# A change to a kernel

A Trainium2 kernel in Tile for eight cores. Each change is traced through the code before it is run; then its result is given, and at the end why.

## The inputs

From the reference program:

~~~python
D_MODEL = 1024
BATCH = 1
SEQ = 256
DEPTH = 2
PLE_DIM = 256
FOX_HEADS = 8
FOX_HEAD_DIM = 64
FOX_WIDTH = FOX_HEADS * FOX_HEAD_DIM
Q_BLOCK = 128
POOL_WINDOWS = (2, 4, 8, 16)
POOL_GROUPS = 4
POOL_GROUP_DIM = 128
POOL_WIDTH = POOL_GROUPS * POOL_GROUP_DIM
GDN_HEADS = 4
GDN_HEAD_DIM = 128
GDN_WIDTH = GDN_HEADS * GDN_HEAD_DIM
GDN_CONV = 4
GDN_CHUNK = 64
N_BRANCHES = 3
IN_SPLITS = (3 * FOX_WIDTH, FOX_HEADS, POOL_WIDTH, 3 * GDN_WIDTH, GDN_HEADS, GDN_HEADS, GDN_WIDTH, N_BRANCHES * D_MODEL)
IN_WIDTH = sum(IN_SPLITS)
PEER_HEADS = 8
PEER_KEYS = 128
PEER_N_EXPERTS = PEER_KEYS * PEER_KEYS
PEER_QUERY_DIM = 256
PEER_HALF = PEER_QUERY_DIM // 2
PEER_TOPK = 16
PEER_TOKEN_BLOCK = 128
DEEPNORM_ALPHA = (2 * DEPTH) ** 0.25
DEEPNORM_BETA = (8 * DEPTH) ** -0.25
LN_EPS = 1e-5
RMS_EPS = 1e-6
L2_EPS = 1e-6
kernel_name = "hybrid_fox_pool_gdn_peer_deepnorm"
~~~

The reference program's inputs, by name, type and shape, before any split over the cores:

~~~text
x: bfloat16 [1, 256, 1024]
p: bfloat16 [2, 1, 256, 256]
w_in: bfloat16 [2, 1024, 7184]
fox_fb: bfloat16 [2, 8]
pool_w: bfloat16 [2, 4, 128, 128]
pool_scale: bfloat16 [2, 512]
gdn_conv: bfloat16 [2, 4, 1, 1536]
gdn_a_log: bfloat16 [2, 4]
gdn_dt_bias: bfloat16 [2, 4]
gdn_norm: bfloat16 [2, 128]
w_branch: bfloat16 [2, 3, 512, 1024]
w_out: bfloat16 [2, 1024, 1024]
ln1_g: bfloat16 [2, 1024]
ln1_b: bfloat16 [2, 1024]
peer_wq: bfloat16 [2, 1024, 2048]
peer_k1: bfloat16 [2, 8, 128, 128]
peer_k2: bfloat16 [2, 8, 128, 128]
peer_u: bfloat16 [2, 16384, 1024]
peer_v: bfloat16 [2, 16384, 1024]
ple_gate: bfloat16 [2, 1024, 1024]
ple_proj: bfloat16 [2, 256, 1024]
ln2_g: bfloat16 [2, 1024]
ln2_b: bfloat16 [2, 1024]
~~~

## The kernel

This version passes the check below. Parts that the changes do not touch are left out, as marked.

~~~python
from contextlib import ExitStack
import ml_dtypes
import numpy as np
import concourse.bass as bass
from concourse import mybir
BF = mybir.dt.bfloat16
F32 = mybir.dt.float32
U32 = mybir.dt.uint32
A = mybir.AluOpType
AF = mybir.ActivationFunctionType
AXX = mybir.AxisListType.X
ALL = ("core_a", "core_b", "hbm")
PAIR = ("core_a", "core_b")
GROUPS = [list(range(8))]
NL = 2
ALPHA = 4 ** 0.25
NEG = -1e30
def input_shard_spec():
    return {
        "fox_fb": (None, ALL),
        "pool_w": (None, PAIR, None, "hbm"),
        "pool_scale": (None, ALL),
# ... lines 23 to 42 left out
    mats = [
        (p == f) * 1.0,
        np.where(f <= p, 0.0, NEG),
        np.where(f >= p, 0.0, NEG),
        (p <= f) * 1.0,
    ]
    for lev in range(7):
# ... lines 50 to 52 left out
    mats = np.stack(mats, axis=1)
# ... lines 54 to 66 left out
def kernel(tc, ins, outs):
    nc = tc.nc
    V, S, G, T, SP = nc.vector, nc.scalar, nc.gpsimd, nc.tensor, nc.sync
    out = outs[0]
    mats_d, band_d, icnt_d = const_tables()
    mats_d = nc.inline_tensor(mats_d, name="c_mats")
    band_d = nc.inline_tensor(band_d, name="c_band")
    icnt_d = nc.inline_tensor(icnt_d, name="c_icnt")
    with ExitStack() as es:
        cst = es.enter_context(tc.sbuf_pool(name="cst", bufs=1))
        wp = es.enter_context(tc.sbuf_pool(name="wp", bufs=1))
        up = es.enter_context(tc.sbuf_pool(name="up", bufs=16))
        vp = es.enter_context(tc.sbuf_pool(name="vp", bufs=10))
        sp_ = es.enter_context(tc.sbuf_pool(name="stg", bufs=6))
        ap_ = es.enter_context(tc.sbuf_pool(name="act", bufs=1))
        psum = {
            "g": es.enter_context(tc.psum_pool(name="pg", bufs=4)),
            "p": es.enter_context(tc.psum_pool(name="pp", bufs=2)),
            "t": es.enter_context(tc.psum_pool(name="pt", bufs=2)),
        }
        def sb(shape, dt, name, pool=None, **k):
            return (pool or ap_).tile(shape, dt, name=name, tag=k.pop("tag", name), **k)
        def ps(shape, dt=F32, tag="p"):
            return psum[tag].tile(shape, dt, name="ps_" + tag, tag=tag)
        def exchange(dst, src, **pat):
            with tc.collective(replica_groups=GROUPS, shared_outs=[dst], sems=1) as cc:
                (recv,) = cc.sems
                inc = cc.remote_dma_broadcast_einops(dst, src, remote_sem=recv, **pat)
                cc.wait_inc(recv, inc, acquire=[dst])
        bulk = []
        gate = []
        def load(dst, src, pace=4):
            ins_ = SP.dma_start(out=dst, in_=src)
            ins_ = getattr(ins_, "ins", ins_)
            info = mybir.DependencyInfo(mybir.DependencyClass.Sync, mybir.DependencyReason.DATA)
            if gate:
                tc.add_manual_dep(ins_, gate[-1].name, info, reason="start of a bulk load")
            if len(bulk) >= pace:
                tc.add_manual_dep(ins_, bulk[-pace].name, info, reason="pace of bulk loads")
            bulk.append(ins_)
        junk = sb([128, 1], F32, "junk", cst)
        zero1 = sb([128, 1], F32, "zero1", cst)
        V.memset(zero1[:], 0.0)
        def preload(func):
            S.activation(junk[:], zero1[:], func)
        def warm(n):
            p = ps([128, 512], tag="t")
            for _ in range(n):
                T.matmul(p[:], lhsT=wz[:, 0:128], rhs=wz[:], start=True, stop=True)
        AG = dict(repeat="R p f -> S p R f")
# ... lines 117 to 122 left out
        mats = sb([128, 11, 128], BF, "mats", cst)
        S.dma_start(out=mats[:, 0:4, :], in_=mats_d[:, 0:4, :])
        ident, fmask, dmask, tri = (mats[:, i, :] for i in range(4))
# ... lines 126 to 131 left out
        def load_w_in(l):
            def cols(dst, c0, n):
                load(dst, w_in[l, :, bass.ds(c0, n)].rearrange("(k p) c -> p k c", p=128), 2 if l else 6)
            wfba = sb([128, 8, 3], BF, f"wfba{l}", wp)
            wg = sb([128, 8, 448], BF, f"wg{l}", wp, tag="wg")
            wf = sb([128, 8, 192], BF, f"wf{l}", wp, tag="wf")
            wpl = sb([128, 8, 128], BF, f"wpl{l}", wp, tag="wpl")
            wgt = sb([128, 8, 384], BF, f"wgt{l}", wp, tag="wgt")
            cols(wfba[:, :, 2:3], h + 3596, 1)
            cols(wfba[:, :, 1:2], h + 3592, 1)
            cols(wfba[:, :, 0:1], pid + 1536, 1)
            cols(wg[:, :, 0:128], h * 128 + 2568, 128)
            if l == 0:
                cv = ins["gdn_conv"]
                def cvrow(dst, c0, n):
                    SP.dma_start(out=dst, in_=cv[:, :, 0, bass.ds(c0, n)].rearrange("l j c -> (l j) c"))
                cvrow(prow[0:8, :], h * 128 + 512, 128)
                cvrow(prow[8:16, :], h * 128, 128)
                cvrow(prow[16:24, 0:64], pid * 64 + 1024, 64)
                cvrow(prow[16:24, 64:128], h * 128 - (pid % 2) * 64 + 1088, 64)
                for i, n in enumerate(("fox_fb", "gdn_a_log", "gdn_dt_bias")):
                    S.dma_start(out=prs[:, i, :], in_=ins[n][:, 0:1].rearrange("l o -> o l").partition_broadcast(128))
            cols(wg[:, :, 128:256], h * 128 + 2056, 128)
            cols(wg[:, :, 256:320], pid * 64 + 3080, 64)
            cols(wg[:, :, 320:384], h * 256 - pid * 64 + 3144, 64)
            if l == 0:
                S.dma_start(out=mats[:, 4:11, :], in_=mats_d[:, 4:11, :])
                for i, n in enumerate(("ln1_g", "ln1_b", "ln2_g", "ln2_b")):
                    SP.dma_start(out=prowb[2 * i : 2 * i + 2, :], in_=ins[n][:, :])
                SP.dma_start(out=prowb[8:10, 0:64], in_=ins["gdn_norm"][:, :])
                SP.dma_start(out=prowb[10:12, 64:128], in_=ins["pool_scale"][:, :])
            for i in range(3):
                cols(wf[:, :, i * 64 : i * 64 + 64], pid * 64 + 512 * i, 64)
            cols(wg[:, :, 384:448], pid * 64 + 3600, 64)
            cols(wpl[:], h * 128 + 1544, 128)
            for i in range(3):
                cols(wgt[:, :, i * 128 : i * 128 + 128], pid * 128 + 4112 + 1024 * i, 128)
            return wfba, wg, wf, wpl, wgt
        w0 = load_w_in(0)
        xo = sb([128, 2, 128], BF, "xo")
        SP.dma_start(out=xo[:], in_=ins["x"][0, :, bass.ds(pid * 128, 128)].rearrange("(b p) c -> p b c", p=128))
        band = sb([128, 2, 256], BF, "band", cst)
        SP.dma_start(out=band[:], in_=band_d[bass.ds((pid // 2) * 256, 256), :].rearrange("(b p) c -> p b c", p=128))
        icnt = sb([128, 256], F32, "icnt", cst)
        SP.dma_start(out=icnt[64:128, :], in_=icnt_d[bass.ds((pid // 2) * 64, 64), :])
# ... lines 177 to 183 left out
        identf = sb([128, 128], F32, "identf", cst)
        V.tensor_copy(identf[:], ident)
        nhalf = sb([128, 2], F32, "nhalf", cst)
        G.memset(nhalf[:], -0.5)
        phalf = sb([128, 2], F32, "phalf", cst)
        G.memset(phalf[:], 0.5)
        hT = sb([128, 8, 256], BF, "hT", tag="hT0")
        for i in range(2):
            p = ps([128, 4, 2, 128], BF, "t")
            for k in range(4):
                for b in range(2):
                    T.transpose(p[:, k, b, :], xn[:, b, (4 * i + k) * 128 : (4 * i + k + 1) * 128], ident)
            (S.copy if i else V.tensor_copy)(hT[:, 4 * i : 4 * i + 4, :], p[:].rearrange("p k b c -> p k (b c)"))
        psc = sb([128, NL, 3], F32, "psc", cst)
        V.tensor_copy(psc[:], prs[:].rearrange("p i l -> p l i"))
        nfb = sb([128, NL], F32, "nfb", cst)
        V.tensor_scalar(nfb[:], psc[:, :, 0], -1.0, None, op0=A.mult)
        nea = sb([128, NL], F32, "nea", cst)
        S.activation(nea[:], psc[:, :, 1], AF.Exp)
        V.tensor_scalar(nea[:], nea[:], -1.0, None, op0=A.mult)
        prm = sb([128, 24], F32, "prm", cst)
        pprm = ps([128, 24], BF, "g")
        T.transpose(pprm[:], prow[:], ident[0:24, 0:24])
        V.tensor_copy(prm[:], pprm[:])
        def make_diag(l, eng):
            dg = sb([128, 12, 128], BF, "dg")
            eng.tensor_tensor(
                dg[:].rearrange("p (c j) f -> p c j f", c=3),
                ident.unsqueeze(1).unsqueeze(1).to_broadcast([128, 3, 4, 128]),
                prm[:].rearrange("p (c l j) -> p l c j", c=3, l=2)[:, l].unsqueeze(3).to_broadcast([128, 3, 4, 128]),
                op=A.mult,
            )
            return dg
# ... lines 217 to 223 left out
        def late_setup():
            pprm = ps([128, 12], BF, "t")
            T.transpose(pprm[:], prowb[:], ident[0:12, 0:12])
            V.tensor_copy(prmb[:], pprm[:])
            V.tensor_scalar(zn[:], prmb[:, 8:10], 0.5, None, op0=A.mult)
            V.tensor_scalar(ah[:], xo[:], ALPHA, None, op0=A.mult)
        def load_rest_a(l):
            w = {}
            w["wbA"] = sb([128, 8, 128], BF, f"wbA{l}", wp, tag="wbA")
            w["wbB"] = sb([64, 8, 128], BF, f"wbB{l}", wp, tag="wbB")
            wb = ins["w_branch"]
            for n in range(3):
                dst = w["wbB"][:] if n == 2 else w["wbA"][n * 64 : n * 64 + 64]
                load(dst, wb[l, n].rearrange("(r p) c -> p r c", p=64))
            w["wpw"] = sb([128, 64], BF, f"wpw{l}", wp, tag="wpw")
            load(w["wpw"][:], ins["pool_w"][l, 0])
            w["kk"] = sb([128, 2, 128], BF, f"kk{l}", wp, tag="kk")
            load(w["kk"][:, 0], ins["peer_k1"][l, 0])
            load(w["kk"][:, 1], ins["peer_k2"][l, 0])
            w["plp"] = sb([128, 2, 128], BF, f"plp{l}", wp, tag="plp")
            load(w["plp"][:], ins["ple_proj"][l].rearrange("(k p) c -> p k c", p=128))
            w["pin"] = sb([128, 2, 256], BF, f"pin{l}", wp, tag="pin")
            load(w["pin"][:], ins["p"][l, 0].rearrange("(b p) c -> p b c", p=128))
            w["wo"] = sb([128, 8, 128], BF, f"wo{l}", wp, tag="wo")
            load(w["wo"][:], ins["w_out"][l].rearrange("(k p) c -> p k c", p=128))
            return w
        def load_rest_b(l, w):
            w["wq"] = sb([128, 8, 256], BF, f"wq{l}", wp, tag="wq")
            load(w["wq"][:], ins["peer_wq"][l].rearrange("(k p) c -> p k c", p=128))
            w["plg"] = sb([128, 8, 128], BF, f"plg{l}", wp, tag="plg")
            load(w["plg"][:], ins["ple_gate"][l].rearrange("(k p) c -> p k c", p=128))
            return w
        def load_u(l):
            us = []
            for j in range(16):
                u = sb([128, 1024], BF, f"u{l}_{j}", sp_, tag="ustg")
                load(u[:], ins["peer_u"][l, j * 128 : (j + 1) * 128, :])
                us.append(u)
            return us
        def load_v(l):
            vs = []
            for j in range(16):
                v = sb([128, 1024], BF, f"v{l}_{j}", *((sp_,) if j < 6 else (vp,)), tag="ustg" if j < 6 else "v")
                load(v[:], ins["peer_v"][l, j * 128 : (j + 1) * 128, :])
                vs.append(v)
            return vs
        def small(name, n=2, dt=F32):
            return sb([128, n], dt, name)
        def mixer(l, hT, ah, wts, dg, rest):
            wfba, wg, wf, wpl, wgt = wts
            L = {"rest": rest, "us": us0}
            def proj(dst, w, c0, n, ks=range(8)):
                for k in ks:
                    T.matmul(dst, lhsT=w[:, k, c0 : c0 + n], rhs=hT[:, k, :], start=k == 0, stop=k == 7)
            def blk(b):
                return slice(b * 128, b * 128 + 128)
            def fill_gen():
# ... lines 281 to 364 left out
                for n in range(3):
# ... lines 366 to 378 left out
                    pg = ps([128, 256])
                    proj(pg[:], wgt, n * 128, 128, range(4))
                    yield
                    proj(pg[:], wgt, n * 128, 128, range(4, 8))
                    S.activation(thg[:, n, :], pg[:], AF.Tanh, scale=0.5)
                    yield
                L["uts"] = []
                for j in range(16):
                    if j == 3:
                        pg = prep_peer(l, L["rest"], L)
                        next(pg, None)
                        yield
                    if j == 5:
# ... lines 392 to 399 left out
            fg = fill_gen()
            def fill(n):
                for _ in range(n):
                    if next(fg, "end") == "end":
                        break
# ... lines 405 to 409 left out
            thg = sb([128, 3, 256], F32, "thg")
            xp = sb([128, 3, 260], BF, "xp")
            G.memset(xp[:, :, 0:3], 0.0)
            pf = ps([128, 2, 3], tag="g")
            for b in range(2):
                for k in range(8):
                    T.matmul(pf[:, b, :], lhsT=hT[:, k, blk(b)], rhs=wfba[:, k, :], start=k == 0, stop=k == 7)
            X = sb([128, 2, 2], F32, "spx")
            V.tensor_scalar(X[:, 1, :], pf[:, :, 2], psc[:, l, 2:3], None, op0=A.add)
            V.tensor_scalar(X[:, 0, :], pf[:, :, 0], -1.0, nfb[:, l : l + 1], op0=A.mult, op1=A.add)
            Xa = sb([128, 2, 2], F32, "spa")
            V.scalar_tensor_tensor(Xa[:], X[:], -1.0, X[:], op0=A.mult, op1=A.max)
            S.activation(Xa[:], Xa[:], AF.Exp, scale=-1.0)
            eb = small("eb")
            S.activation(eb[:], pf[:, :, 1], AF.Exp, scale=-1.0)
            S.activation(Xa[:], Xa[:], AF.Ln, bias=1.0)
            preload(AF.Tanh)
            spv = sb([128, 2, 2], F32, "spv")
            V.scalar_tensor_tensor(spv[:], X[:], 0.0, Xa[:], op0=A.max, op1=A.add)
            gsf = sb([128, 2, 2], F32, "gsf")
            V.tensor_scalar(gsf[:, 1, :], spv[:, 1, :], nea[:, l : l + 1], None, op0=A.mult)
            V.tensor_scalar(gsf[:, 0, :], spv[:, 0, :], 8.0, None, op0=A.mult)
            ghl = sb([128, 2, 2, 2], BF, "ghl")
            V.tensor_copy(ghl[:, 0], gsf[:])
            V.tensor_tensor(ghl[:, 1], gsf[:], ghl[:, 0], op=A.subtract)
            def gcol(dst, kind, mat, b, start=False, stop=False):
                for i in range(2):
                    T.matmul(dst, lhsT=ghl[:, i, kind, b : b + 1].to_broadcast([128, 128]), rhs=mat, start=start and i == 0, stop=stop and i == 1)
            beta = small("beta")
            V.tensor_scalar(beta[:], eb[:], 1.0, None, op0=A.add)
            V.reciprocal(beta[:], beta[:])
            kq = sb([128, 2, 256], BF, "kq")
            for i in range(2):
                pk = ps([128, 256], tag="g")
                proj(pk[:], wg, 128 * i, 128)
                xc = (S.copy if i else V.tensor_copy)(xp[:, i, 3:259], pk[:])
            if l:
                gate.append(getattr(xc, "ins", xc))
                L["us"] = load_u(l)
                load_rest_b(l, L["rest"])
            def conv(i):
                pc = ps([128, 256], tag="g")
                for j in range(4):
                    T.matmul(pc[:], lhsT=dg[:, 4 * i + j, :], rhs=xp[:, i, j : j + 256], start=j == 0, stop=j == 3)
                th = sb([128, 256], F32, f"thk{i}")
                S.activation(th[:], pc[:], AF.Tanh, scale=0.5)
                V.scalar_tensor_tensor(kq[:, i, :], th[:], 1.0, pc[:], op0=A.add, op1=A.mult)
# ... lines 457 to 471 left out
            dec = sb([128, 3, 128], F32, "dec")
# ... lines 473 to 486 left out
            ss = small("ss")
            V.reciprocal(ss[:], sk[:])
            V.tensor_tensor(ss[:], ss[:], beta[:], op=A.mult)
            hs = small("hs")
            G.tensor_tensor(hs[:], sk[:], phalf[:], op=A.pow)
            G.tensor_scalar(hs[:], hs[:], 0.5, None, op0=A.mult)
            fill(2)
            Lp = sb([128, 3, 128], BF, "Lp")
            V.scalar_tensor_tensor(Lp[:, 0:2, :], pKK[:, 0:2, :], ss[:, 0:1], dec[:, 0:2, :], op0=A.mult, op1=A.mult)
            V.scalar_tensor_tensor(Lp[:, 2, :], pKK[:, 2, :], ss[:, 1:2], dec[:, 2, :], op0=A.mult, op1=A.mult)
            BT = sb([128, 7, 2, 128], BF, "BT", tag="d4")
            Ld = Lp[:, 0:3:2, :]
            for lev in range(7):
                (V if lev < 2 else G).tensor_tensor(BT[:, lev], Ld, mats[:, 4 + lev, :].unsqueeze(1).to_broadcast([128, 2, 128]), op=A.mult)
            X2 = [sb([128, 2, 128], BF, f"Tx{b}", tag=f"Tx{b}0") for b in range(2)]
            for b in range(2):
                V.tensor_tensor(X2[b][:, 1], ident, BT[:, 0, b, :], op=A.subtract)
            for b in range(2):
                pB = ps([128, 128], tag="g")
                T.matmul(pB[:], lhsT=BT[:, 0, b, :], rhs=ident, start=True, stop=True)
                V.tensor_tensor(X2[b][:, 0], ident, pB[:], op=A.subtract)
            G.tensor_tensor(kqs[:, 1], kq[:, 1], kq[:, 1], op=A.mult)
            fill(1)
            pKQ = ps([128, 3, 128])
            T.matmul(pKQ[:, 0:2, :].rearrange("p a b -> p (a b)"), lhsT=kq[:, 0, blk(0)], rhs=kq[:, 1, :], start=True, stop=True)
            T.matmul(pKQ[:, 2, :], lhsT=kq[:, 0, blk(1)], rhs=kq[:, 1, blk(1)], start=True, stop=True)
            Ap = sb([128, 3, 128], BF, "Ap")
            V.scalar_tensor_tensor(Ap[:, 0:2, :], pKQ[:, 0:2, :], ss[:, 0:1], dec[:, 0:2, :], op0=A.mult, op1=A.mult)
            V.scalar_tensor_tensor(Ap[:, 2, :], pKQ[:, 2, :], ss[:, 1:2], dec[:, 2, :], op0=A.mult, op1=A.mult)
            for lev in range(1, 7):
                P1s = []
                for b in range(2):
                    p1 = ps([128, 128], tag="g")
                    T.matmul(p1[:], lhsT=BT[:, lev, b, :], rhs=X2[b][:, 0, :], start=True, stop=True)
                    P1 = sb([128, 128], BF, f"P1{b}")
                    S.copy(P1[:], p1[:])
                    P1s.append(P1)
                fill(1)
                for b in range(2):
                    P1 = P1s[b]
                    p2 = ps([128, 2, 128], tag="g")
                    Xn = sb([128, 2, 128], BF, f"Tx{b}", tag=f"Tx{b}{lev % 2}")
                    T.matmul(p2[:, 1, :], lhsT=P1[:], rhs=X2[b][:, 1, :], start=True, stop=True)
                    if lev < 6:
                        T.matmul(p2[:, 0, :], lhsT=X2[b][:, 1, :], rhs=P1[:], start=True, stop=True)
                        V.tensor_tensor(Xn[:], X2[b][:], p2[:], op=A.subtract)
                    else:
                        V.tensor_tensor(Xn[:, 1], X2[b][:, 1], p2[:, 1], op=A.subtract)
                    X2[b] = Xn
                fill(1)
            wv = sb([128, 2, 128], BF, "wv")
            pw = ps([128, 128], tag="g")
            T.matmul(pw[:], lhsT=X2[0][:, 1, :], rhs=r[:, 0, :], start=True, stop=True)
            V.tensor_copy(wv[:, 0, :], pw[:])
            psq = ps([128, 2], tag="g")
            for b in range(2):
                T.matmul(psq[:, b : b + 1], lhsT=kqs[:, 1, blk(b)], rhs=onesb[:], start=True, stop=True)
            cq = small("cq")
            V.tensor_scalar(cq[:], psq[:], 4e-6, 1.28e-4, op0=A.add, op1=A.mult)
# ... lines 546 to 548 left out
            T.matmul(pm[:], lhsT=Lp[:, 1, :], rhs=wv[:, 0, :], start=True, stop=True)
            r2 = sb([128, 128], BF, "r2")
            V.tensor_tensor(r2[:], r[:, 1, :], pm[:], op=A.subtract)
            T.matmul(po[:, 0, :], lhsT=Ap[:, 0, :], rhs=wv[:, 0, :], start=True, stop=True)
            fill(1)
            pw1 = ps([128, 128], tag="g")
            T.matmul(pw1[:], lhsT=X2[1][:, 1, :], rhs=r2[:], start=True, stop=True)
            S.copy(wv[:, 1, :], pw1[:])
            T.matmul(po[:, 1, :], lhsT=Ap[:, 1, :], rhs=wv[:, 0, :], start=True, stop=False)
            fill(1)
            T.matmul(po[:, 1, :], lhsT=Ap[:, 2, :], rhs=wv[:, 1, :], start=False, stop=True)
            so = small("so")
            osq = sb([128, 2, 128], BF, "osq")
# ... lines 562 to 566 left out
            on = sb([128, 2, 64], BF, "on")
# ... lines 568 to 579 left out
            def branch(w, a, lo, hi):
                p = ps([128, 256], tag="g")
                for R in range(8):
                    T.matmul(p[:], lhsT=w[lo:hi, R, :], rhs=a[lo:hi, R, :], start=R == 0, stop=R == 7)
                return p
            m0 = sb([128, 256], F32, "m0")
            m1 = sb([128, 256], F32, "m1")
            p = branch(rest["wbA"], L["ag1"], 0, 64)
            V.scalar_tensor_tensor(m0[:], thg[:, 0, :], 1.0, p[:], op0=A.add, op1=A.mult)
            p = branch(rest["wbA"], L["ag1"], 64, 128)
            V.scalar_tensor_tensor(m1[:], thg[:, 1, :], 1.0, p[:], op0=A.add, op1=A.mult)
            V.tensor_tensor(m0[:], m0[:], m1[:], op=A.add)
            fill(1)
            p = branch(rest["wbB"], ag2, 0, 64)
            m2 = sb([128, 256], F32, "m2", tag="thv")
            V.scalar_tensor_tensor(m2[:], thg[:, 2, :], 1.0, p[:], op0=A.add, op1=A.mult)
            mg = sb([128, 256], BF, "mg")
            V.tensor_tensor(mg[:], m0[:], m2[:], op=A.add)
            mT = sb([128, 8, 256], BF, "mT", tag="b4")
            exchange(mT[:], mg[:], **AG)
# ... lines 600 to 627 left out
        def ln_rows(l, which, n):
            return [lnf[:, l, 2 * which + i, :].unsqueeze(1).to_broadcast([128, n, 128]) for i in range(2)]
        def ln_T(l, which, xh, n):
            p = [ps([128, 128], tag="g") for _ in range(n)]
            for i in range(n):
                T.transpose(p[i][:], xh[:, i, :], identf[:])
            c = which * 4 + l
            return p, prmb[:, c : c + 1], prmb[:, c + 2 : c + 3]
        def ln1(l, y, fill):
            xh = ln_core(l, 0, y, (0, 1), lambda: fill(6))
            hi = sb([128, 256], BF, "ho")
# ... lines 639 to 646 left out
            hT = sb([128, 8, 256], BF, "hT", tag="hT1")
            hL = sb([128, 8, 256], BF, "hL", tag="a4")
            with tc.collective(replica_groups=GROUPS, shared_outs=[hT[:], hL[:]], sems=2) as cc:
                r1, r2 = cc.sems
                i1 = cc.remote_dma_broadcast_einops(hT[:], hi[:], remote_sem=r1, **AG)
                i2 = cc.remote_dma_broadcast_einops(hL[:], lo[:], remote_sem=r2, **AG)
                cc.wait_inc(r1, i1, acquire=[hT[:]])
                cc.wait_inc(r2, i2, acquire=[hL[:]])
            fill(30)
            if l == 0:
# ... lines 657 to 664 left out
        def ln2_block(l, y, b, last, hT, ah):
# ... lines 666 to 677 left out
            p, g, bb = ln_T(l, 1, xh, 1)
            ho = sb([128, 128], BF, f"ho2{b}")
            S.activation(ho[:], p[0][:], AF.Identity, scale=g, bias=bb)
            exchange(hT[:, :, b * 128 : b * 128 + 128], ho[:], **AG)
            G.tensor_tensor(ah[:, b, :], xh[:, 0], lnf[:, l, 2, :], op=A.mult)
            G.tensor_tensor(ah[:, b, :], ah[:, b, :], lnf[:, l, 3, :], op=A.add)
        def prep_peer(l, rest, L):
            kT = sb([128, 2, 128], BF, "kT")
            p = ps([128, 2, 128], BF)
# ... lines 687 to 703 left out
        def peer(l, hT, hL, ah, L):
# ... lines 705 to 708 left out
            def act(j0, j1):
                for jp in range(j0, j1):
                    p = ps([128, 2, 256])
                    for jj in range(2):
                        for k in range(8):
                            T.matmul(p[:, jj, :], lhsT=uts[2 * jp + jj][:, k, :], rhs=hT[:, k, :], start=k == 0, stop=k == 7)
                    S.activation(gact[:, 2 * jp : 2 * jp + 2, :], p[:], AF.Gelu)
            pq = ps([128, 2, 256])
            for i in range(2):
                for k in range(16):
                    T.matmul(pq[:, i, :], lhsT=rest["wq"][:, k % 8, i * 128 : i * 128 + 128], rhs=(hL if k // 8 else hT)[:, k % 8, :], start=k == 0, stop=k == 15)
            qT = sb([128, 2, 256], BF, "qT", tag="kq")
            gate.append(getattr(qc := S.copy(qT[:], pq[:]), "ins", qc))
            vs = load_v(l)
            nxt = None
            if l < NL - 1:
                nxt = (load_w_in(l + 1), make_diag(l + 1, G), load_rest_a(l + 1))
            act(0, 1)
            qL = sb([128, 2, 256], BF, "qL", tag="m0")
            V.tensor_tensor(qL[:], pq[:], qT[:], op=A.subtract)
            psc_ = [ps([128, 2, 128], tag="g") for _ in range(2)]
            for b in range(2):
                for i in range(2):
                    T.matmul(psc_[b][:, i, :], lhsT=qT[:, i, b * 128 : b * 128 + 128], rhs=kT[:, i, :], start=True, stop=False)
                    T.matmul(psc_[b][:, i, :], lhsT=qL[:, i, b * 128 : b * 128 + 128], rhs=kT[:, i, :], start=False, stop=True)
            d3s = {}
            def topk(b):
# ... lines 736 to 746 left out
                cand = sb([128, 16, 16], F32, f"cand{b}", tag=("dec", "pr")[b])
# ... lines 748 to 760 left out
                xr = sb([128, 2, 16, 16], BF, f"xr{b}", tag=("xr", "m0")[b])
# ... lines 762 to 773 left out
                yield
                V.max_index(pos[:, 8:16], tv[:, 8:16], ctmp[:])
                yield
                ntm = small(f"ntm{b}", 1)
                V.tensor_scalar(ntm[:], tv[:, 0:1], -1.0, None, op0=A.mult)
                yield
                wt = sb([128, 16], F32, f"wt{b}")
                wsum = small(f"wsum{b}", 1)
                G.tensor_scalar(ntm[:], ntm[:], 0.5, None, op0=A.mult)
                th = sb([128, 16], F32, f"wth{b}")
                S.activation(th[:], tv[:], AF.Tanh, bias=ntm[:], scale=0.5)
                G.tensor_scalar(wt[:], th[:], 1.0, None, op0=A.add)
                G.tensor_scalar(th[:], th[:], -1.0, 1.0, op0=A.mult, op1=A.add)
                kd = sb([128, 2, 16], U32, f"kd{b}")
                V.tensor_scalar(kd[:, 0, :], pos[:], 4, None, op0=A.logical_shift_right)
# ... lines 789 to 794 left out
                eq = sb([128, 2, 16, 16], BF, f"eq{b}", tag=("eq", "fqk")[b])
# ... lines 796 to 799 left out
                    op=A.is_equal,
                )
                yield
                V.reciprocal(th[:], th[:])
                yield
                G.tensor_tensor(wt[:], wt[:], th[:], op=A.mult)
                V.tensor_tensor(eq[:], eq[:], xr[:], op=A.mult)
                yield
                R3 = sb([128, 3, 16], BF, f"R3{b}")
                n = 8
                while n > 1:
                    V.tensor_tensor(eq[:, :, 0:n, :], eq[:, :, 0:n, :], eq[:, :, n : 2 * n, :], op=A.add)
                    yield
                    n //= 2
                V.tensor_tensor(R3[:, 0:2, :], eq[:, :, 0, :], eq[:, :, 1, :], op=A.add)
                yield
                V.tensor_reduce(wsum[:], wt[:], axis=AXX, op=A.add)
                yield
                V.reciprocal(wsum[:], wsum[:])
                yield
                V.tensor_scalar(R3[:, 2, :], wt[:], wsum[:], None, op0=A.mult)
                yield
                pr3 = ps([16, 3, 128], BF, "t")
# ... lines 823 to 831 left out
            def onehots(b):
                def bc(f):
                    return d3s[b][:, f, :].unsqueeze(1).to_broadcast([128, 128, 16])
                O2 = sb([128, 128, 16], BF, "O2", tag="a4")
                V.tensor_tensor(O2[:], iorep[:], bc(1), op=A.is_equal)
                O1 = sb([128, 128, 16], BF, "O1", tag="b4")
                V.tensor_tensor(O1[:], iorep[:], bc(0), op=A.is_equal)
                V.tensor_tensor(O1[:], O1[:], bc(2), op=A.mult)
                OO[b] = O2, O1
            def build_w(b):
                O2, O1 = OO[b]
                Ws = sb([128, 8, 16, 16], BF, f"Ws{b}", tag=("d4", "Ws1")[b])
                for q in range(4):
                    p = ps([128, 4, 128], tag="g")
                    for t in range(4):
                        T.matmul(p[:, t, :], lhsT=O2[:, :, 4 * q + t], rhs=O1[:, :, 4 * q + t], start=True, stop=True)
                    dst = Ws[:].rearrange("p s i t -> p t (s i)")[:, 4 * q : 4 * q + 4, :]
                    (V.tensor_copy if q == 3 else S.copy)(dst, p[:])
                wr = sb([128, 8, 256], BF, f"Wr{b}", tag=("c4", "Wr1")[b])
                exchange(wr[:], Ws[:].rearrange("p s i t -> p s (i t)"), **A2A)
                Wr[b] = wr
            def gate_mul(b):
                gb = gact[:, :, b * 128 : b * 128 + 128].rearrange("p j (r t) -> p j r t", t=16)
                wb = Wr[b][:].rearrange("p r (j t) -> p j r t", t=16)
                for q in range(4):
                    V.tensor_tensor(gb[:, 4 * q : 4 * q + 4], gb[:, 4 * q : 4 * q + 4], wb[:, 4 * q : 4 * q + 4], op=A.mult)
            base = sb([128, 2, 128], F32, "base", tag="thz")
            def ple():
                ppg = ps([128, 2, 128])
                for b in range(2):
                    for k in range(8):
                        T.matmul(ppg[:, b, :], lhsT=hT[:, k, b * 128 : b * 128 + 128], rhs=rest["plg"][:, k, :], start=k == 0, stop=k == 7)
                thp = sb([128, 2, 128], F32, "thp", tag="kqs")
                S.activation(thp[:], ppg[:], AF.Tanh, scale=0.5)
                G.tensor_tensor(base[:], thp[:], pj[:], op=A.mult)
                G.tensor_tensor(base[:], base[:], pj[:], op=A.add)
                G.tensor_tensor(base[:], base[:], ah[:], op=A.add)
            def step(g):
                next(g, None)
# ... lines 871 to 873 left out
            for n, b in enumerate(order):
                if n % 9 == 0 and n_act < 6:
                    act(n_act, n_act + 1)
                    n_act += 1
                step(tk[b])
            onehots(0)
            act(6, 7)
            build_w(0)
            onehots(1)
            act(7, 8)
            build_w(1)
            gate_mul(0)
            ple()
            y = sb([128, 2, 128], F32, "y2", tag="y")
            frs = []
            nhT = nah = None
            if l < NL - 1:
                nhT = sb([128, 8, 256], BF, "hT", tag="hT0")
                nah = sb([128, 2, 128], F32, "ah", tag="ah0")
            def finish(b):
                p = ps([128, 128], tag="g")
                for R in range(8):
                    T.matmul(p[:], lhsT=ident, rhs=frs[b][:, R, :], start=R == 0, stop=R == 7)
                V.tensor_tensor(y[:, b, :], base[:, b, :], p[:], op=A.add)
                yield from ln2_block(l, y, b, l == NL - 1, nhT, nah)
            fin0 = finish(0)
            for b in range(2):
                fo = sb([128, 8, 128], BF, f"fo{b}", tag=("thg", "e2")[b])
                pv = [ps([128, 512]) for _ in range(2)]
                for j in range(16):
                    if b and j == 6:
                        next(fin0, None)
                    if b and j == 13:
                        next(fin0, None)
                    for hf in range(2):
                        T.matmul(pv[hf][:], lhsT=gact[:, j, b * 128 : b * 128 + 128], rhs=vs[j][:, hf * 512 : hf * 512 + 512], start=j == 0, stop=j == 15)
# ... lines 910 to 924 left out
        rest0 = load_rest_a(0)
        us0 = load_u(0)
        for i, n in enumerate(("ln1_g", "ln1_b", "ln2_g", "ln2_b")):
            SP.dma_start(out=lnr[:, :, i, :], in_=ins[n][:, :].partition_broadcast(128))
        load_rest_b(0, rest0)
        with tc.manual_schedule(engines={mybir.EngineType.PE, mybir.EngineType.DVE, mybir.EngineType.Activation}):
            nxt = (w0, dg, rest0)
            for l in range(NL):
                y, L = mixer(l, hT, ah, *nxt)
                hT, ah, hL = ln1(l, y, L["fill"])
                hT, ah, nxt = peer(l, hT, hL, ah, L)
~~~

## The check

Each version is built for the chip and then run in the instruction-level simulator with its race detector on. The run must end, and the outputs must be finite and agree with the reference within bounds. A version can fail by a data race, a semaphore race, a deadlock, NaN or inf, wrong values, a read of memory that it has not written, or a refusal by the build. The simulator fills memory that was never written with NaN and refuses most reads of bytes that still belong to an earlier tile. Tile gives a tile its slot at its first write; tiles of one tag take their slots in the order in which the code first writes them, while other ready work may be reordered; a deadlock over slots is found when the kernel is built. The race detector takes semaphore waits and drains, with what follows from them, as order. Queue order serves between TensorE's matmuls and transposes, except in the row-tile case below; on another engine it does not order a compute instruction's write after an earlier compute instruction's read, whatever the distance. It also counts as data races, when nothing orders them, two engines on one PSUM bank and 32-partition quadrant, reads included; two matmuls from different row tiles of one tiling mode into one bank and quadrant; and two Pool instructions in which different Q7 cores both read or both write the same 16 partitions, the cores being counted from each operand's start partition. A wait on an engine's compute instruction covers its earlier compute instructions. Most reads of SBUF or PSUM bytes last written under another tensor's name are refused, padding included.

## Change 1, to the kernel above

~~~diff
--- before.py
+++ after.py
@@ -76,8 +76,7 @@
         cst = es.enter_context(tc.sbuf_pool(name="cst", bufs=1))
         wp = es.enter_context(tc.sbuf_pool(name="wp", bufs=1))
         up = es.enter_context(tc.sbuf_pool(name="up", bufs=16))
-        vp = es.enter_context(tc.sbuf_pool(name="vp", bufs=10))
-        sp_ = es.enter_context(tc.sbuf_pool(name="stg", bufs=6))
+        sp_ = es.enter_context(tc.sbuf_pool(name="stg", bufs=16))
         ap_ = es.enter_context(tc.sbuf_pool(name="act", bufs=1))
         psum = {
             "g": es.enter_context(tc.psum_pool(name="pg", bufs=4)),
@@ -139,8 +138,8 @@
             wgt = sb([128, 8, 384], BF, f"wgt{l}", wp, tag="wgt")
             cols(wfba[:, :, 2:3], h + 3596, 1)
             cols(wfba[:, :, 1:2], h + 3592, 1)
+            cols(wg[:, :, 0:128], h * 128 + 2568, 128)
             cols(wfba[:, :, 0:1], pid + 1536, 1)
-            cols(wg[:, :, 0:128], h * 128 + 2568, 128)
             if l == 0:
                 cv = ins["gdn_conv"]
                 def cvrow(dst, c0, n):
@@ -155,7 +154,7 @@
             cols(wg[:, :, 256:320], pid * 64 + 3080, 64)
             cols(wg[:, :, 320:384], h * 256 - pid * 64 + 3144, 64)
             if l == 0:
-                S.dma_start(out=mats[:, 4:11, :], in_=mats_d[:, 4:11, :])
+                SP.dma_start(out=mats[:, 4:11, :], in_=mats_d[:, 4:11, :])
                 for i, n in enumerate(("ln1_g", "ln1_b", "ln2_g", "ln2_b")):
                     SP.dma_start(out=prowb[2 * i : 2 * i + 2, :], in_=ins[n][:, :])
                 SP.dma_start(out=prowb[8:10, 0:64], in_=ins["gdn_norm"][:, :])
@@ -187,6 +186,7 @@
         G.memset(nhalf[:], -0.5)
         phalf = sb([128, 2], F32, "phalf", cst)
         G.memset(phalf[:], 0.5)
+        warm(6)
         hT = sb([128, 8, 256], BF, "hT", tag="hT0")
         for i in range(2):
             p = ps([128, 4, 2, 128], BF, "t")
@@ -199,6 +199,7 @@
         nfb = sb([128, NL], F32, "nfb", cst)
         V.tensor_scalar(nfb[:], psc[:, :, 0], -1.0, None, op0=A.mult)
         nea = sb([128, NL], F32, "nea", cst)
+        preload(AF.Ln)
         S.activation(nea[:], psc[:, :, 1], AF.Exp)
         V.tensor_scalar(nea[:], nea[:], -1.0, None, op0=A.mult)
         prm = sb([128, 24], F32, "prm", cst)
@@ -256,14 +257,14 @@
         def load_u(l):
             us = []
             for j in range(16):
-                u = sb([128, 1024], BF, f"u{l}_{j}", sp_, tag="ustg")
+                u = sb([128, 1024], BF, f"u{l}_{j}", sp_, tag="v")
                 load(u[:], ins["peer_u"][l, j * 128 : (j + 1) * 128, :])
                 us.append(u)
             return us
         def load_v(l):
             vs = []
             for j in range(16):
-                v = sb([128, 1024], BF, f"v{l}_{j}", *((sp_,) if j < 6 else (vp,)), tag="ustg" if j < 6 else "v")
+                v = sb([128, 1024], BF, f"v{l}_{j}", sp_, tag="v")
                 load(v[:], ins["peer_v"][l, j * 128 : (j + 1) * 128, :])
                 vs.append(v)
             return vs
@@ -410,6 +411,8 @@
             thg = sb([128, 3, 256], F32, "thg")
             xp = sb([128, 3, 260], BF, "xp")
             G.memset(xp[:, :, 0:3], 0.0)
+            if l == 0:
+                warm(5)
             pf = ps([128, 2, 3], tag="g")
             for b in range(2):
                 for k in range(8):
@@ -422,16 +425,25 @@
             S.activation(Xa[:], Xa[:], AF.Exp, scale=-1.0)
             eb = small("eb")
             S.activation(eb[:], pf[:, :, 1], AF.Exp, scale=-1.0)
-            S.activation(Xa[:], Xa[:], AF.Ln, bias=1.0)
-            preload(AF.Tanh)
-            spv = sb([128, 2, 2], F32, "spv")
-            V.scalar_tensor_tensor(spv[:], X[:], 0.0, Xa[:], op0=A.max, op1=A.add)
-            gsf = sb([128, 2, 2], F32, "gsf")
-            V.tensor_scalar(gsf[:, 1, :], spv[:, 1, :], nea[:, l : l + 1], None, op0=A.mult)
-            V.tensor_scalar(gsf[:, 0, :], spv[:, 0, :], 8.0, None, op0=A.mult)
-            ghl = sb([128, 2, 2, 2], BF, "ghl")
-            V.tensor_copy(ghl[:, 0], gsf[:])
-            V.tensor_tensor(ghl[:, 1], gsf[:], ghl[:, 0], op=A.subtract)
+            for i in range(2):
+                pk = ps([128, 256], tag="g")
+                proj(pk[:], wg, 128 * i, 128)
+                xc = V.tensor_copy(xp[:, i, 3:259], pk[:])
+                if i == 0:
+                    S.activation(Xa[:], Xa[:], AF.Ln, bias=1.0)
+                    preload(AF.Tanh)
+                    spv = sb([128, 2, 2], F32, "spv")
+                    V.scalar_tensor_tensor(spv[:], X[:], 0.0, Xa[:], op0=A.max, op1=A.add)
+                    gsf = sb([128, 2, 2], F32, "gsf")
+                    V.tensor_scalar(gsf[:, 1, :], spv[:, 1, :], nea[:, l : l + 1], None, op0=A.mult)
+                    V.tensor_scalar(gsf[:, 0, :], spv[:, 0, :], 8.0, None, op0=A.mult)
+                    ghl = sb([128, 2, 2, 2], BF, "ghl")
+                    V.tensor_copy(ghl[:, 0], gsf[:])
+                    V.tensor_tensor(ghl[:, 1], gsf[:], ghl[:, 0], op=A.subtract)
+            if l:
+                gate.append(getattr(xc, "ins", xc))
+                L["us"] = load_u(l)
+                load_rest_b(l, L["rest"])
             def gcol(dst, kind, mat, b, start=False, stop=False):
                 for i in range(2):
                     T.matmul(dst, lhsT=ghl[:, i, kind, b : b + 1].to_broadcast([128, 128]), rhs=mat, start=start and i == 0, stop=stop and i == 1)
@@ -439,14 +451,6 @@
             V.tensor_scalar(beta[:], eb[:], 1.0, None, op0=A.add)
             V.reciprocal(beta[:], beta[:])
             kq = sb([128, 2, 256], BF, "kq")
-            for i in range(2):
-                pk = ps([128, 256], tag="g")
-                proj(pk[:], wg, 128 * i, 128)
-                xc = (S.copy if i else V.tensor_copy)(xp[:, i, 3:259], pk[:])
-            if l:
-                gate.append(getattr(xc, "ins", xc))
-                L["us"] = load_u(l)
-                load_rest_b(l, L["rest"])
             def conv(i):
                 pc = ps([128, 256], tag="g")
                 for j in range(4):
@@ -490,53 +494,54 @@
             hs = small("hs")
             G.tensor_tensor(hs[:], sk[:], phalf[:], op=A.pow)
             G.tensor_scalar(hs[:], hs[:], 0.5, None, op0=A.mult)
-            fill(2)
             Lp = sb([128, 3, 128], BF, "Lp")
-            V.scalar_tensor_tensor(Lp[:, 0:2, :], pKK[:, 0:2, :], ss[:, 0:1], dec[:, 0:2, :], op0=A.mult, op1=A.mult)
-            V.scalar_tensor_tensor(Lp[:, 2, :], pKK[:, 2, :], ss[:, 1:2], dec[:, 2, :], op0=A.mult, op1=A.mult)
+            for b in range(2):
+                V.scalar_tensor_tensor(Lp[:, 2 * b, :], pKK[:, 2 * b, :], ss[:, b : b + 1], dec[:, 2 * b, :], op0=A.mult, op1=A.mult)
             BT = sb([128, 7, 2, 128], BF, "BT", tag="d4")
             Ld = Lp[:, 0:3:2, :]
             for lev in range(7):
                 (V if lev < 2 else G).tensor_tensor(BT[:, lev], Ld, mats[:, 4 + lev, :].unsqueeze(1).to_broadcast([128, 2, 128]), op=A.mult)
-            X2 = [sb([128, 2, 128], BF, f"Tx{b}", tag=f"Tx{b}0") for b in range(2)]
-            for b in range(2):
-                V.tensor_tensor(X2[b][:, 1], ident, BT[:, 0, b, :], op=A.subtract)
+            X2 = [[sb([128, 128], BF, f"Tx{b}{c}", tag=f"Tx{b}{c}0") for c in range(2)] for b in range(2)]
+            for b in range(2):
+                V.tensor_tensor(X2[b][1][:], ident, BT[:, 0, b, :], op=A.subtract)
             for b in range(2):
                 pB = ps([128, 128], tag="g")
                 T.matmul(pB[:], lhsT=BT[:, 0, b, :], rhs=ident, start=True, stop=True)
-                V.tensor_tensor(X2[b][:, 0], ident, pB[:], op=A.subtract)
+                V.tensor_tensor(X2[b][0][:], ident, pB[:], op=A.subtract)
             G.tensor_tensor(kqs[:, 1], kq[:, 1], kq[:, 1], op=A.mult)
-            fill(1)
-            pKQ = ps([128, 3, 128])
-            T.matmul(pKQ[:, 0:2, :].rearrange("p a b -> p (a b)"), lhsT=kq[:, 0, blk(0)], rhs=kq[:, 1, :], start=True, stop=True)
-            T.matmul(pKQ[:, 2, :], lhsT=kq[:, 0, blk(1)], rhs=kq[:, 1, blk(1)], start=True, stop=True)
-            Ap = sb([128, 3, 128], BF, "Ap")
-            V.scalar_tensor_tensor(Ap[:, 0:2, :], pKQ[:, 0:2, :], ss[:, 0:1], dec[:, 0:2, :], op0=A.mult, op1=A.mult)
-            V.scalar_tensor_tensor(Ap[:, 2, :], pKQ[:, 2, :], ss[:, 1:2], dec[:, 2, :], op0=A.mult, op1=A.mult)
             for lev in range(1, 7):
                 P1s = []
                 for b in range(2):
                     p1 = ps([128, 128], tag="g")
-                    T.matmul(p1[:], lhsT=BT[:, lev, b, :], rhs=X2[b][:, 0, :], start=True, stop=True)
+                    T.matmul(p1[:], lhsT=BT[:, lev, b, :], rhs=X2[b][0][:], start=True, stop=True)
                     P1 = sb([128, 128], BF, f"P1{b}")
-                    S.copy(P1[:], p1[:])
+                    S.activation(P1[:], p1[:], AF.Copy, scale=-1.0)
                     P1s.append(P1)
-                fill(1)
+                if lev == 1:
+                    pKQ = ps([128, 3, 128])
+                    T.matmul(pKQ[:, 0:2, :].rearrange("p a b -> p (a b)"), lhsT=kq[:, 0, blk(0)], rhs=kq[:, 1, :], start=True, stop=True)
+                    T.matmul(pKQ[:, 2, :], lhsT=kq[:, 0, blk(1)], rhs=kq[:, 1, blk(1)], start=True, stop=True)
+                    Ap = sb([128, 3, 128], BF, "Ap")
+                    V.scalar_tensor_tensor(Lp[:, 1, :], pKK[:, 1, :], ss[:, 0:1], dec[:, 1, :], op0=A.mult, op1=A.mult)
+                else:
+                    fill(1)
                 for b in range(2):
-                    P1 = P1s[b]
-                    p2 = ps([128, 2, 128], tag="g")
-                    Xn = sb([128, 2, 128], BF, f"Tx{b}", tag=f"Tx{b}{lev % 2}")
-                    T.matmul(p2[:, 1, :], lhsT=P1[:], rhs=X2[b][:, 1, :], start=True, stop=True)
-                    if lev < 6:
-                        T.matmul(p2[:, 0, :], lhsT=X2[b][:, 1, :], rhs=P1[:], start=True, stop=True)
-                        V.tensor_tensor(Xn[:], X2[b][:], p2[:], op=A.subtract)
-                    else:
-                        V.tensor_tensor(Xn[:, 1], X2[b][:, 1], p2[:, 1], op=A.subtract)
+                    P1, X = P1s[b], X2[b]
+                    Xn = [None, None]
+                    for c in range(2) if lev < 6 else (1,):
+                        p2 = ps([128, 128], tag="g")
+                        T.matmul(p2[:], lhsT=X[1][:] if c == 0 else P1[:], rhs=P1[:] if c == 0 else X[1][:], start=True, stop=False)
+                        T.matmul(p2[:], lhsT=ident, rhs=X[c][:], start=False, stop=True)
+                        Xn[c] = sb([128, 128], BF, f"Tx{b}{c}", tag=f"Tx{b}{c}{lev % 2}")
+                        (S.copy if c and lev < 6 else V.tensor_copy)(Xn[c][:], p2[:])
                     X2[b] = Xn
+                if lev == 1:
+                    V.scalar_tensor_tensor(Ap[:, 0:2, :], pKQ[:, 0:2, :], ss[:, 0:1], dec[:, 0:2, :], op0=A.mult, op1=A.mult)
+                    V.scalar_tensor_tensor(Ap[:, 2, :], pKQ[:, 2, :], ss[:, 1:2], dec[:, 2, :], op0=A.mult, op1=A.mult)
                 fill(1)
             wv = sb([128, 2, 128], BF, "wv")
             pw = ps([128, 128], tag="g")
-            T.matmul(pw[:], lhsT=X2[0][:, 1, :], rhs=r[:, 0, :], start=True, stop=True)
+            T.matmul(pw[:], lhsT=X2[0][1][:], rhs=r[:, 0, :], start=True, stop=True)
             V.tensor_copy(wv[:, 0, :], pw[:])
             psq = ps([128, 2], tag="g")
             for b in range(2):
@@ -552,7 +557,7 @@
             T.matmul(po[:, 0, :], lhsT=Ap[:, 0, :], rhs=wv[:, 0, :], start=True, stop=True)
             fill(1)
             pw1 = ps([128, 128], tag="g")
-            T.matmul(pw1[:], lhsT=X2[1][:, 1, :], rhs=r2[:], start=True, stop=True)
+            T.matmul(pw1[:], lhsT=X2[1][1][:], rhs=r2[:], start=True, stop=True)
             S.copy(wv[:, 1, :], pw1[:])
             T.matmul(po[:, 1, :], lhsT=Ap[:, 1, :], rhs=wv[:, 0, :], start=True, stop=False)
             fill(1)
@@ -678,6 +683,7 @@
             p, g, bb = ln_T(l, 1, xh, 1)
             ho = sb([128, 128], BF, f"ho2{b}")
             S.activation(ho[:], p[0][:], AF.Identity, scale=g, bias=bb)
+            preload(AF.Ln)
             exchange(hT[:, :, b * 128 : b * 128 + 128], ho[:], **AG)
             G.tensor_tensor(ah[:, b, :], xh[:, 0], lnf[:, l, 2, :], op=A.mult)
             G.tensor_tensor(ah[:, b, :], ah[:, b, :], lnf[:, l, 3, :], op=A.add)
@@ -713,19 +719,24 @@
                         for k in range(8):
                             T.matmul(p[:, jj, :], lhsT=uts[2 * jp + jj][:, k, :], rhs=hT[:, k, :], start=k == 0, stop=k == 7)
                     S.activation(gact[:, 2 * jp : 2 * jp + 2, :], p[:], AF.Gelu)
-            pq = ps([128, 2, 256])
+            qT = sb([128, 2, 256], BF, "qT", tag="kq")
+            qL = sb([128, 2, 256], BF, "qL", tag="m0")
+            pq = [ps([128, 256], tag="g") for _ in range(2)]
+            for k in range(16):
+                if k < 8:
+                    for i in range(2):
+                        T.matmul(pq[i][:], lhsT=rest["wq"][:, k, i * 128 : i * 128 + 128], rhs=hT[:, k, :], start=k == 0, stop=False)
             for i in range(2):
-                for k in range(16):
-                    T.matmul(pq[:, i, :], lhsT=rest["wq"][:, k % 8, i * 128 : i * 128 + 128], rhs=(hL if k // 8 else hT)[:, k % 8, :], start=k == 0, stop=k == 15)
-            qT = sb([128, 2, 256], BF, "qT", tag="kq")
-            gate.append(getattr(qc := S.copy(qT[:], pq[:]), "ins", qc))
+                for k in range(8):
+                    T.matmul(pq[i][:], lhsT=rest["wq"][:, k, i * 128 : i * 128 + 128], rhs=hL[:, k, :], start=False, stop=k == 7)
+                qc = S.copy(qT[:, i, :], pq[i][:])
+                V.tensor_tensor(qL[:, i, :], pq[i][:], qT[:, i, :], op=A.subtract)
+            gate.append(getattr(qc, "ins", qc))
             vs = load_v(l)
             nxt = None
             if l < NL - 1:
                 nxt = (load_w_in(l + 1), make_diag(l + 1, G), load_rest_a(l + 1))
             act(0, 1)
-            qL = sb([128, 2, 256], BF, "qL", tag="m0")
-            V.tensor_tensor(qL[:], pq[:], qT[:], op=A.subtract)
             psc_ = [ps([128, 2, 128], tag="g") for _ in range(2)]
             for b in range(2):
                 for i in range(2):
@@ -775,11 +786,10 @@
                 V.max_index(pos[:, 8:16], tv[:, 8:16], ctmp[:])
                 yield
                 ntm = small(f"ntm{b}", 1)
-                V.tensor_scalar(ntm[:], tv[:, 0:1], -1.0, None, op0=A.mult)
+                V.tensor_scalar(ntm[:], tv[:, 0:1], -0.5, None, op0=A.mult)
                 yield
                 wt = sb([128, 16], F32, f"wt{b}")
                 wsum = small(f"wsum{b}", 1)
-                G.tensor_scalar(ntm[:], ntm[:], 0.5, None, op0=A.mult)
                 th = sb([128, 16], F32, f"wth{b}")
                 S.activation(th[:], tv[:], AF.Tanh, bias=ntm[:], scale=0.5)
                 G.tensor_scalar(wt[:], th[:], 1.0, None, op0=A.add)
@@ -800,19 +810,15 @@
                     op=A.is_equal,
                 )
                 yield
+                V.tensor_tensor(eq[:], eq[:], xr[:], op=A.mult)
+                yield
+                R3 = sb([128, 3, 16], BF, f"R3{b}")
                 V.reciprocal(th[:], th[:])
                 yield
+                with nc.allow_low_precision(reason="one nonzero term per sum"):
+                    V.tensor_reduce(R3[:, 0:2, :], eq[:].rearrange("p a m c -> p a c m"), axis=AXX, op=A.add)
+                yield
                 G.tensor_tensor(wt[:], wt[:], th[:], op=A.mult)
-                V.tensor_tensor(eq[:], eq[:], xr[:], op=A.mult)
-                yield
-                R3 = sb([128, 3, 16], BF, f"R3{b}")
-                n = 8
-                while n > 1:
-                    V.tensor_tensor(eq[:, :, 0:n, :], eq[:, :, 0:n, :], eq[:, :, n : 2 * n, :], op=A.add)
-                    yield
-                    n //= 2
-                V.tensor_tensor(R3[:, 0:2, :], eq[:, :, 0, :], eq[:, :, 1, :], op=A.add)
-                yield
                 V.tensor_reduce(wsum[:], wt[:], axis=AXX, op=A.add)
                 yield
                 V.reciprocal(wsum[:], wsum[:])
@@ -836,8 +842,9 @@
                 V.tensor_tensor(O2[:], iorep[:], bc(1), op=A.is_equal)
                 O1 = sb([128, 128, 16], BF, "O1", tag="b4")
                 V.tensor_tensor(O1[:], iorep[:], bc(0), op=A.is_equal)
+                OO[b] = O2, O1
+                yield
                 V.tensor_tensor(O1[:], O1[:], bc(2), op=A.mult)
-                OO[b] = O2, O1
             def build_w(b):
                 O2, O1 = OO[b]
                 Ws = sb([128, 8, 16, 16], BF, f"Ws{b}", tag=("d4", "Ws1")[b])
@@ -876,14 +883,16 @@
                     act(n_act, n_act + 1)
                     n_act += 1
                 step(tk[b])
-            onehots(0)
+            for _ in onehots(0):
+                pass
             act(6, 7)
             build_w(0)
-            onehots(1)
+            oh1 = onehots(1)
+            next(oh1)
             act(7, 8)
-            build_w(1)
+            ple()
             gate_mul(0)
-            ple()
+            next(oh1, None)
             y = sb([128, 2, 128], F32, "y2", tag="y")
             frs = []
             nhT = nah = None
@@ -901,6 +910,8 @@
                 fo = sb([128, 8, 128], BF, f"fo{b}", tag=("thg", "e2")[b])
                 pv = [ps([128, 512]) for _ in range(2)]
                 for j in range(16):
+                    if b == 0 and j == 4:
+                        build_w(1)
                     if b and j == 6:
                         next(fin0, None)
                     if b and j == 13:
@@ -927,7 +938,7 @@
         for i, n in enumerate(("ln1_g", "ln1_b", "ln2_g", "ln2_b")):
             SP.dma_start(out=lnr[:, :, i, :], in_=ins[n][:, :].partition_broadcast(128))
         load_rest_b(0, rest0)
-        with tc.manual_schedule(engines={mybir.EngineType.PE, mybir.EngineType.DVE, mybir.EngineType.Activation}):
+        with tc.manual_schedule(engines={mybir.EngineType.PE, mybir.EngineType.DVE, mybir.EngineType.Activation, mybir.EngineType.Pool}):
             nxt = (w0, dg, rest0)
             for l in range(NL):
                 y, L = mixer(l, hT, ah, *nxt)
~~~

### Trace

1. Hunks in order.
 - Pools: `vp` (10) and `stg` (6) become one pool of 16; u and v tiles share tag "v".
 - `load_w_in`: the `wg[:, :, 0:128]` load is moved one place earlier; `mats[:, 4:11]` moves from the S queue to SP.
 - Setup: `warm(6)`, `preload(AF.Ln)`; in `mixer`, `warm(5)` for l == 0.
 - The projection loop moves ahead of the softplus; both `xp` copies go to V.
 - Delta-rule inverse: Lp block 1 is deferred, X2 is split into single tiles, P1 is negated, the subtraction is done by an identity matmul, and pKQ moves into lev 1. Four `fill` calls go.
 - `ln2_block`: `preload(AF.Ln)`.
 - `peer`: pq becomes two "g" banks; qL is computed earlier.
 - `topk`: -0.5 is folded into ntm; one reduce replaces the tree.
 - `onehots` becomes a generator, `ple` moves up, and `build_w(1)` moves into the b == 0 value loop.
 - Pool joins `manual_schedule`.

2. Slots of tag "v". A tile is 1024 bf16, 2048 bytes; 10 + 6 slots become 16, so space is equal. u0_0..u0_15 take 16 free slots. v0_0 takes the slot of u0_0, whose readers are the transposes in `fill_gen`; `fill(30)` in `ln1` runs before `load_v` in `peer`. v0_15 follows u0_15 in the same way. Next, `load_u(1)` in mixer 1 needs the v0 tiles, last read by the `pv` matmuls of peer 0, all traced earlier. Can the load gate close a cycle? `load_u(1)` is gated on `xc`, which needs pk, hT and wg, none of them a u or v tile of layer 1. No cycle.

3. Setup loads and warm-ups. `wg[:, :, 0:128]` and `wfba` columns are disjoint destinations; only position in `bulk` changes, and each pace edge points backwards. `mats[:, 4:11]` is written by one queue and first read at `BT`. `warm` writes a "t" bank that nobody reads. It uses `wz`, whose definition is left out; `warm` is defined above, before both calls. `preload` writes `junk` from `zero1`, which `V.memset` has filled. Ln of 0 gives -inf in `junk`, or a very negative constant. Does that inf count? Nothing printed reads `junk`, and it goes to no output. Whether the checker watches such a scratch value is not printed; this remains a small risk.

4. Softplus order. ACT: Exp Xa, Exp eb, Ln Xa, preload Tanh. V: X, Xa, copy of pk0, spv, gsf, ghl, copy of pk1. "g" slots: pf, pk0, pk1 make three of four. spv waits on Ln, which waits on Exp only; no loop between V and ACT. pf is read by V and by ACT in one bank: X is done before Xa, and `S.activation(eb...)` follows S's Exp of Xa, which waits for V's Xa, later than both V reads of pf. Ordered. `gcol` reads ghl after it is written. For l == 1, `xc` at loop end is the i = 1 copy; the gate is the same point as before.

5. Deferred Lp block. `Lp[:, 2 * b]` gives blocks 0 and 2 with scalars ss 0 and 1, as before. `Ld = Lp[:, 0:3:2, :]` reads just those. Block 1 is written at lev 1 with ss[:, 0:1], dec block 1; its reader `lhsT=Lp[:, 1, :]` comes after the loop. No unwritten read.

6. Can pKK's longer life deadlock with pKQ? pKK now lives past the pKQ matmul in the text (its allocation is left out). pKK's last reader is `V.scalar_tensor_tensor(Lp[:, 1, :], ...)`, which needs pKK, ss and dec, not pKQ; V's earlier items (X2, the pB subtraction) need only PE work ahead of pKQ. So V runs on and pKK is released. V's Ap ops come after it. At lev 1 no fill is issued between, and the lev 1 trailing `fill(1)` comes after the last pKQ reader. Closed.

7. The inverse. lev 1, b = 0: P1 = -(BT^T X0). c = 0: X1^T·P1 + I·X0 = X0 - X1^T(BT^T X0), the old value. c = 1: P1^T X1 + X1, also the old value. `start=True, stop=False` then `start=False, stop=True` hit the same bank with nothing else writing that bank. Banks in each of levels 2 to 5: p1 twice, p2 four times, against four "g" slots; the fifth allocation waits for `S.activation(P1[:]...)`, which waits on p1 only. Tags: the start is `Tx..0`, lev 1 writes `..1`, lev 2 writes `..0`, whose old readers are all in lev 1. lev 6 writes `..0` for c = 1 only; index 0 is None, and later code reads `X2[0][1]` and `X2[1][1]`. The name `X` is rebound to a list; its earlier use, spv, is past. Bytes: 4 × 512 becomes 8 × 256. `AF.Copy` with immediate scale fits `func(scale * in + bias)` in the Trainium skill's ScalarE page; the function is in every table set.

8. Fewer fills. Before: 2, 1, then 12 in the loop; now 11 in the loop, so four fewer before `branch(rest["wbA"], L["ag1"], ...)` and `thg[:, 2, :]`. If the generator has not yet reached those points, the read is of unwritten thg. Generator lines 281 to 364 and the fills in 457 to 486 and 562 to 579 are left out, so the count cannot be formed. The tail is handled by `fill(6)` and `fill(30)`, and `fill` breaks at "end". Open, without evidence of a shortfall.

9. peer's pq. k = 0..7 accumulate hT into both banks with `stop=False`; then hL k = 0..7 with stop at 7: 16 terms each, as before. `k` from 8 to 15 does nothing. S.copy writes qT, V subtracts pq minus qT and so waits for S: no same-bank overlap. PE meanwhile writes only the other bank. psc_ takes two more "g" banks. qL takes tag "m0" after V's final m0 read in the mixer; xr1 follows psc_'s matmuls.

10. topk. Old: tanh(0.5·tv + 0.5·(-tv0)); new: ntm = -0.5·tv0 directly. Same. The reduce view "p a m c -> p a c m" sums the third dimension, which the tree halved by n; output [128, 2, 16] fits R3. Bf16 output is covered by `allow_low_precision`, and each sum has one nonzero index at most 127, exact. The reciprocal of th now precedes `G.tensor_tensor(wt...)` still. Yields fall by three; `step` uses `next(g, None)`, so an exhausted generator is harmless.

11. onehots and build_w. `next(oh1)` writes O2 (a4) and O1 (b4) after build_w(0)'s matmuls, sets OO[1], and stops; `next(oh1, None)` multiplies O1. build_w(1) at b = 0, j = 4 comes after this. Both "p" slots then hold pv, but build_w uses "g", and pv banks are untouched. V's O1 multiply sits behind `gate_mul(0)`, which waits for the exchange of Wr[0], issued earlier in build_w(0); no dependence on build_w(1). `ple` takes one "p" bank and frees it at ACT's Tanh before pv. `gate_mul(1)` is in the left-out lines around 910 to 924; if after the j loop, Wr[1] exists.

12. Pool in program order. Printed Pool work includes the memset of `xp`, BT levels 2 to 6, kqs, hs, make_diag(1), topk's th and wt, base, ah. Each depends on items earlier in the text. `make_diag(l + 1, G)` needs the dg slot, freed by layer 0's conv matmuls. No printed Pool item waits on a later Pool item.

13. Weighing. No printed line yields a certain failure. The riskiest point is pKK staying live past the pKQ matmul, closed by V's block-1 write needing nothing of pKQ. What stays open is the fill count. The forecast is a pass, with that reservation.

Verdict before the run: it passes the check (chance of passing: 70 in 100).

### Result

The version produced NaN or inf.

~~~text
concourse.bass_interp.WorkerFailure: Worker process crashed during simulation: 1 (exit code 1), 2 (exit code 1), 3 (exit code 1), 4 (exit code 1), 5 (exit code 1), 6 (exit code 1), 7 (exit code 1), 8 (exit code 1)
Worker 1 raised bass_rust.NonfiniteError: dt.float32@zero1_119_set:[[1, 128], [1, 1]]_acted has 128 nonfinite elements, 100%
(The other workers' errors are in this exception's `raised`, and on stderr.)
~~~

## Trying a fix

Step 3 already names the fault: `preload(AF.Ln)` takes the log of `zero1`. The message's `zero1_119_set` result is nonfinite in 128 of 128 elements, so scratch values count. A finite argument is needed in `preload`, which also serves the second added call, in `ln2_block`.

~~~diff
--- before.py
+++ after.py
@@ -108,5 +108,5 @@
         V.memset(zero1[:], 0.0)
         def preload(func):
-            S.activation(junk[:], zero1[:], func)
+            S.activation(junk[:], zero1[:], func, bias=1.0)
         def warm(n):
             p = ps([128, 512], tag="t")
~~~

With `bias=1.0` the argument is 1 in all 128 rows: Ln gives 0 and the printed Tanh preload stays finite, while `zero1` keeps its value. The softplus line already uses Ln with this bias, so the form builds. No tile or space is added. The run stopped in setup, so later faults may have been hidden: the fill count in left-out lines and Pool in program order. Those keep the chance well below certain. Chance of passing: 77 in 100.

The patched version read memory that it had not written, or went out of bounds.

~~~text
concourse.bass_interp.WorkerFailure: Worker process crashed during simulation: 1 (exit code 1), 2 (exit code 1), 3 (exit code 1), 4 (exit code 1), 5 (exit code 1), 6 (exit code 1), 7 (exit code 1), 8 (exit code 1)
Worker 1 raised RuntimeError: Attempt to read data for sbuf tensor thg_296 (id: 69) accessed memory that's uninitialized
(The other workers' errors are in this exception's `raised`, and on stderr.)
~~~

### A second try, on top of the first

The first fault is gone; the run now shows a second one that it hid, which step 8 left open. The message refuses a read of tensor `thg_296` (id 69) as uninitialized. `thg[:, n, :]` is written only by the Tanh of `fill_gen`, which runs as far as `fill` calls drive it, while the `branch` lines read blocks 0 to 2 at fixed places. From `hs` to the end of the loop the kernel made 2 + 1 + 12 = 15 steps; the change makes 11, so a block, likely the last, is read first in program order. The deleted `fill(2)`, `fill(1)` and the `else` at `lev == 1` set it off. A repair must supply four steps before `branch`. After the `Ap` writes of `lev == 1`, pKK and pKQ have had their last printed reads, so this place adds no step while either waits.

~~~diff
--- before.py
+++ after.py
@@ -539,5 +539,5 @@
                     V.scalar_tensor_tensor(Ap[:, 0:2, :], pKQ[:, 0:2, :], ss[:, 0:1], dec[:, 0:2, :], op0=A.mult, op1=A.mult)
                     V.scalar_tensor_tensor(Ap[:, 2, :], pKQ[:, 2, :], ss[:, 1:2], dec[:, 2, :], op0=A.mult, op1=A.mult)
-                fill(1)
+                fill(5 if lev == 1 else 1)
             wv = sb([128, 2, 128], BF, "wv")
             pw = ps([128, 128], tag="g")
~~~

Five steps at the end of lev 1 equal the old 2 + 1 + 2, so from there on the generator stands where the passing kernel had it, and all later reads of thg and uts see the old progress. No tile is added, and the slots of pKK and pKQ can be freed by then. Risks left: a left-out generator step that moves past BT or X2, and faults in `peer` that no run has reached yet. Chance of passing: 77 in 100.

The patched version passed the check.

The run confirms that both faults are gone from the check; the patched version was not run on a chip. The second try cures the read of unwritten `thg`. The first only quiets the check on a scratch value that no printed line reads. The stretch from `hs` to the end of lev 1 stays free of fills; the missing steps are made up at its end. "A repair must supply four steps" is too strong: four restores the old count, while how many steps the reads need rests on left-out lines, as does "likely the last". "A finite argument is needed" is also wrong: the argument 0 is finite, and what is needed is an argument at which the function's result is finite.

## Why change 1 failed

Two rules decide the case. The first comes from the message of the first run: the simulator checks an activation's result, whether or not anything printed reads it. What protected these lines before was that the kernel's printed preload is `preload(AF.Tanh)`, and tanh(0) = 0, while its printed real Ln has `bias=1.0`.

The second comes from the check: a version can fail by a read of memory that it has not written. Work done by a generator exists in the program only as far as its `next` calls have gone when the reader is traced. Tile adds no wait that orders a read after a write that comes later in the program. For blocks 1 and 2 of `thg` the passing kernel was protected by its number of `fill` steps alone; no printed line ties those reads to the generator's progress.

On a chip the first fault is harmless as far as the printed lines show: `junk` is read by none of them, and the Trainium skill's ScalarE page gives ±0 a per-function special result, with no fault described. The second is a fault of the program itself, since `m0`, `m1` or `m2` would be computed from bytes that the Tanh had not yet written.

The trace in hindsight. Step 3 went wrong. It reached the exact value, "Ln of 0 gives -inf in `junk`", then set it aside because "Nothing printed reads `junk`, and it goes to no output". It left the matter as "a small risk", although the check lists NaN or inf as a failure without limiting it to the outputs. The step should have been followed to a forecast of NaN or inf. Step 13 then wrote that no printed line yields a certain failure, and did not carry step 3's reservation.

Step 8 asked the right question, and the second run shows that the shortfall was real. Its "Open, without evidence of a shortfall" weighed this too lightly: the removed steps had no printed replacement before the `branch` lines, and the `fill(6)` and `fill(30)` that it offers for the tail come after those reads.

Step 1 miscounts: three `fill` calls go, `fill(2)`, one `fill(1)` and the first one of lev 1, which together are the four generator steps that step 8 counts.

To carry over. When a change adds a table-preload activation on a dummy input, evaluate the function at that input: a nonfinite result fails this check even if its destination is never read. When a change removes steps of a generator, count whether it still reaches each tile before the code that reads it.
